# A change to a kernel

A Trainium2 kernel in Tile for eight cores. Each change is traced through the code before it is run; then its result is given, and at the end why.

## The inputs

From the reference program:

~~~python
D_MODEL = 2048
BATCH = 1
SEQ = 256
DEPTH = 1
MIX_W = D_MODEL // 2
M_HEADS = 4
M_DH = MIX_W // M_HEADS
M_CONV = 4
M_CHUNK = 128
DA_HEADS = 8
DA_DH = MIX_W // (2 * DA_HEADS)
SB_HEADS = 8
SB_DH = MIX_W // SB_HEADS
Q_BLOCK = 128
N_BRANCH = 3
D_FF = ((8 * D_MODEL // 3 + 255) // 256) * 256
FF_CONV = 3
N_MOD = 6
EPS = 1e-6
IN_SIZES = (MIX_W, MIX_W, MIX_W, MIX_W, M_HEADS, M_HEADS,
            MIX_W, MIX_W, MIX_W,
            MIX_W, MIX_W, MIX_W,
            D_MODEL, D_MODEL, D_MODEL)
N_IN = sum(IN_SIZES)
kernel_name = "hybrid_mlstm_diffattn_stickbreak_convffn"
_drawn_inputs = setup_float32
def setup_float32(seed: int = 0) -> dict:
    key = jax.random.key(0)
    ks = jax.random.split(key, 24)
    nrm = jax.random.normal
    L, D = DEPTH, D_MODEL
    return {
        "x": nrm(ks[0], (BATCH, SEQ, D), jnp.float32),
        "c": nrm(ks[1], (BATCH, D), jnp.float32),
        "w_ada": nrm(ks[2], (L, D, N_MOD * D), jnp.float32) * (0.5 * D ** -0.5),
        "b_ada": nrm(ks[3], (L, N_MOD * D), jnp.float32) * 0.02,
        "g_mix": 1.0 + 0.02 * nrm(ks[4], (L, D), jnp.float32),
        "g_ffn": 1.0 + 0.02 * nrm(ks[5], (L, D), jnp.float32),
        "w_in": nrm(ks[6], (L, D, N_IN), jnp.float32) * D ** -0.5,
        "b_gate_if": jnp.concatenate([0.1 * nrm(ks[7], (L, M_HEADS), jnp.float32),
                                      3.0 + 0.5 * nrm(ks[8], (L, M_HEADS), jnp.float32)], axis=-1),
        "w_mconv": nrm(ks[9], (L, M_CONV, 2 * MIX_W), jnp.float32) * M_CONV ** -0.5,
        "g_mout": 1.0 + 0.02 * nrm(ks[10], (L, M_HEADS, M_DH), jnp.float32),
        "g_dq": 1.0 + 0.02 * nrm(ks[11], (L, DA_DH), jnp.float32),
        "g_dk": 1.0 + 0.02 * nrm(ks[12], (L, DA_DH), jnp.float32),
        "lam_q1": 0.1 * nrm(ks[13], (L, DA_DH), jnp.float32),
        "lam_k1": 0.1 * nrm(ks[14], (L, DA_DH), jnp.float32),
        "lam_q2": 0.1 * nrm(ks[15], (L, DA_DH), jnp.float32),
        "lam_k2": 0.1 * nrm(ks[16], (L, DA_DH), jnp.float32),
        "g_dsub": 1.0 + 0.02 * nrm(ks[17], (L, 2 * DA_DH), jnp.float32),
        "w_branch": nrm(ks[18], (L, N_BRANCH, MIX_W, D), jnp.float32) * MIX_W ** -0.5,
        "w_out": nrm(ks[19], (L, D, D), jnp.float32) * D ** -0.5,
        "w_up": nrm(ks[20], (L, D, 2 * D_FF), jnp.float32) * D ** -0.5,
        "w_ffconv": nrm(ks[21], (L, FF_CONV, D_FF), jnp.float32) * FF_CONV ** -0.5,
        "w_down": nrm(ks[22], (L, D_FF, D), jnp.float32) * D_FF ** -0.5,
    }
def setup_float32(seed=0):
    import zlib
    import numpy as np
    out = dict(_drawn_inputs(seed))
    spreads = {}
    factors = {'g_mix': 8.0,
     'g_ffn': 8.0,
     'g_mout': 8.0,
     'g_dq': 8.0,
     'g_dk': 8.0,
     'lam_q1': 8.0,
     'lam_k1': 8.0,
     'lam_q2': 8.0,
     'lam_k2': 8.0,
     'g_dsub': 8.0}
    for name, (base, spread) in spreads.items():
        noise = np.random.default_rng([zlib.crc32(name.encode()), seed]).standard_normal(out[name].shape)
        drawn = base * np.exp(spread * noise) if base else spread * noise
        out[name] = __import__('jax').numpy.asarray(drawn.astype(out[name].dtype))
    for name, factor in factors.items():
        out[name] = (out[name] * factor).astype(out[name].dtype)
    return out
def setup_inputs():
    return {k: jnp.asarray(v).astype(jnp.bfloat16) for k, v in setup_float32(0).items()}
~~~

## The kernel

This version passes the check below.

~~~python
from concourse import mybir
import concourse.bass as bass
from concourse.replica_groups import get_hbm_peer
BF = mybir.dt.bfloat16
FH = mybir.dt.float16
F32 = mybir.dt.float32
AF = mybir.ActivationFunctionType
OP = mybir.AluOpType
AX = mybir.AxisListType
EPS = 1e-6
G8 = [list(range(8))]
def input_shard_spec():
    c8 = ("core_a", "core_b", "hbm")
    return {
        "w_branch": (None, None, None, c8),
        "w_out": (None, None, c8),
        "w_down": (None, c8, None),
        "w_ffconv": (None, None, c8),
    }
def kernel(tc, ins, outs):
    nc = tc.nc
    V, S, T, P, SP = nc.vector, nc.scalar, nc.tensor, nc.gpsimd, nc.sync
    out = outs[0][0]
    pid = SP.partition_id()
    pidv = V.partition_id()
    pida = S.partition_id()
    ev = pidv % 2
    pidp = P.partition_id()
    ea = pida % 2
    import contextlib
    with contextlib.ExitStack() as ctx:
        cp = ctx.enter_context(tc.sbuf_pool(name="const", bufs=1))
        ap_ = ctx.enter_context(tc.sbuf_pool(name="act", bufs=1))
        wr = ctx.enter_context(tc.sbuf_pool(name="wring", bufs=21))
        tp = ctx.enter_context(tc.sbuf_pool(name="tmp", bufs=2))
        pz = ctx.enter_context(tc.psum_pool(name="pz", bufs=4))
        pq = ctx.enter_context(tc.psum_pool(name="pq", bufs=4))
        def zt():
            return pz.tile([128, 512], F32, name="z", tag="z")
        def qt(shape=(128, 512), dt=F32):
            return pq.tile(list(shape), dt, name="q", tag="q")
        PIN = tc.keep_in_program_order
        class InOrder:
            def __getattr__(self, name):
                return lambda *a, **kw: PIN(getattr(nc.tensor, name)(*a, **kw))
        T = InOrder()
        loads = []
        after = []
        def load(o, i):
            n = o.shape[-1]
            for f in ((0, n // 2), (n // 2, n)) if n >= 1024 else ((0, n),):
                if n >= 1024:
                    load1(o[:, f[0]:f[1]], i[:, f[0]:f[1]])
                elif len(o.shape) == 3 and (o.shape[1] * n >= 2048 or n == 448):
                    m = o.shape[1] // 2
                    load1(o[:, 0:m, :], i[:, 0:m, :])
                    load1(o[:, m:, :], i[:, m:, :])
                else:
                    load1(o, i)
        def load1(o, i, eng=None):
            d = (eng or SP).dma_start(out=o, in_=i)
            while after:
                tc.add_manual_dep(
                    d.ins, after.pop().ins.name,
                    mybir.DependencyInfo(mybir.DependencyClass.Sync, mybir.DependencyReason.DATA),
                    reason="behind the gather")
            if eng is None:
                if len(loads) >= 12:
                    tc.add_manual_dep(
                        d.ins, loads[-3 if 46 < len(loads) < 74 else -4].ins.name,
                        mybir.DependencyInfo(mybir.DependencyClass.Sync, mybir.DependencyReason.DATA),
                        reason="pace")
                loads.append(d)
            return d
        def wtile(shape=(128, 8, 256)):
            return wr.tile(list(shape), BF, name="w", tag="w")
        class Halves:
            def __init__(self, a, b):
                self.t = (a, b)
            def __getitem__(self, idx):
                p_, k, c = idx
                return self.t[k // 8][p_, k % 8, c]
        w_in = ins["w_in"][0].rearrange("(k p) n -> p k n", p=128)
        w_ada = ins["w_ada"][0].rearrange("(k p) n -> p k n", p=128)
        x = ins["x"][0]
        x_r = cp.tile([128, 512], BF, name="x_r")
        SP.dma_start(out=x_r[:], in_=x[bass.ds(pid * 32, 32), :].rearrange("t (q f) -> q t f", q=4))
        def load_w(src, cols):
            ts = [wtile(), wtile()]
            col0 = 0
            for off, n in cols:
                for kk in range(2):
                    load(ts[kk][:, :, col0:col0 + n], src[:, 8 * kk:8 * kk + 8, bass.ds(off, n)])
                col0 += n
            return Halves(*ts)
        wif_r = cp.tile([128, 2, 8], BF, name="wif_r")
        wa = {}
        wa[1] = load_w(w_ada, [(pid * 256 + 2048, 256)])
        wa[0] = load_w(w_ada, [(pid * 256, 256)])
        rowA = cp.tile([128, 128], BF, name="rowA")
        NB = 48
        rowB = cp.tile([NB, 128], BF, name="rowB")
        P.memset(rowB[:], 0.0)
        R_C, R_GM, R_BA = 0, 16, 32
        R_GF, R_MC, R_FC, R_GO, R_GQ, R_GK, R_GS = 0, 16, 24, 42, 43, 44, 45
        def ld(o, i):
            S.dma_start(out=o, in_=i)
        def ldp(o, i):
            P.dma_start(out=o, in_=i)
        ld(rowA[R_C:R_C + 16, :], ins["c"][0].rearrange("(a b) -> a b", b=128))
        ld(rowA[R_BA:R_BA + 96, :], ins["b_ada"][0].rearrange("(a b) -> a b", b=128))
        ld(rowA[R_GM:R_GM + 16, :], ins["g_mix"][0].rearrange("(a b) -> a b", b=128))
        fc = ins["w_ffconv"][0]
        lamv = cp.tile([128, 4, 64], BF, name="lamv")
        bif = cp.tile([1, 2], BF, name="bif")
        def fcol(n, j, i):
            r = R_FC + 5 * j + i if i < 5 else R_FC + 15 + j
            return vb[0:n, r:r + 1]
        id32 = cp.tile([128, 128], F32, name="id32")
        P.memset(id32[:], 1.0)
        P.affine_select(out=id32[:], in_=id32[:], pattern=[[-1, 128]], compare_op=OP.is_equal, fill=0.0, base=0, channel_multiplier=1)
        idb = cp.tile([128, 128], BF, name="idb")
        V.tensor_copy(idb[:], id32[:])
        idh = cp.tile([128, 128], FH, name="idh")
        V.tensor_copy(idh[:], id32[:])
        mneg = cp.tile([128, 128], BF, name="mneg")
        P.memset(mneg[:], 0.0)
        P.affine_select(out=mneg[:], in_=mneg[:], pattern=[[-1, 128]], compare_op=OP.is_ge, fill=-1e30, base=0, channel_multiplier=1)
        mneg1 = cp.tile([128, 128], BF, name="mneg1")
        P.memset(mneg1[:], 0.0)
        P.affine_select(out=mneg1[:], in_=mneg1[:], pattern=[[-1, 128]], compare_op=OP.is_gt, fill=-1e30, base=0, channel_multiplier=1)
        one32 = cp.tile([128, 256], F32, name="one32")
        P.memset(one32[:], 1.0)
        oneb = cp.tile([128, 128], BF, name="oneb")
        P.memset(oneb[:], 1.0)
        blk = cp.tile([128, 128], F32, name="blk")
        P.memset(blk[:], 0.0)
        P.memset(blk[0:64, 0:64], 1.0)
        P.memset(blk[64:128, 64:128], 1.0)
        mod4 = cp.tile([128, 4, 32], F32, name="mod4")
        V.tensor_reduce(mod4[:, 0, :], id32[:].rearrange("p (a b) -> p b a", b=32), AX.X, OP.add)
        for a in range(1, 4):
            V.tensor_copy(mod4[:, a, :], mod4[:, 0, :])
        epsc = cp.tile([128, 1], F32, name="epsc")
        P.memset(epsc[:], EPS)
        mhalf = cp.tile([128, 2], F32, name="mhalf")
        P.memset(mhalf[:], -0.5)
        def rsq(o, i, scale):
            n = o.shape[-1]
            if n > 2:
                S.activation(o, i, AF.Ln, scale=scale, bias=epsc[:, 0:1])
                S.activation(o, o, AF.Exp, scale=-0.5)
            else:
                V.tensor_scalar(o, i, scale, EPS, OP.mult, OP.add)
                P.tensor_tensor(o, o, mhalf[:, 0:n], OP.pow)
        def silu2(o, e, y):
            S.activation(e, y, AF.Tanh, scale=0.5)
            V.scalar_tensor_tensor(o, e, 1.0, y, OP.add, OP.mult)
        ag_m1 = cp.tile([128, 8, 4], F32, name="ag_m1")
        wif8 = cp.tile([128, 8, 2, 8], BF, name="wif8")
        ag_d = cp.tile([128, 8, 256], FH, name="ag_d")
        ag_s = cp.tile([128, 8, 256], FH, name="ag_s")
        ag_m = [cp.tile([128, 8, 128], FH, name=f"ag_mm{h}") for h in range(2)]
        xTg = cp.tile([128, 8, 16, 32], FH, name="xTg")
        xg2 = xTg[:].bitcast(BF).rearrange("p r k t -> p (r k t)")
        ag_g = [xg2[:, 2048 * h:2048 * h + 2048].rearrange("p (r b f) -> p r b f", r=8, b=2) for h in range(2)]
        dqk = cp.tile([128, 2, 256], FH, name="dqk")
        sqk = cp.tile([128, 2, 256], FH, name="sqk")
        vds = cp.tile([128, 2, 2, 128], FH, name="vds")
        mqk = cp.tile([128, 2, 2, 256], FH, name="mqk")
        vmo = cp.tile([128, 2, 2, 256], FH, name="vmo")
        ag_x = [cp.tile([128, 8, 260], BF, name=f"ag_x{h}") for h in range(2)]
        shared = [t[:] for t in [ag_m1, wif8, ag_d, ag_s, *ag_m, xTg, *ag_x, dqk, sqk, vds, mqk, vmo]]
        cc = ctx.enter_context(tc.collective(replica_groups=G8, shared_outs=shared, sems=22))
        a2a = [t.rearrange("p r b f -> p r (b f)") for t in ag_g]
        fin = [t[:].bitcast(BF) for t in (ag_d, ag_s)]
        sem_i = [0]
        def gather(dst, src, pat, kind="repeat"):
            s = cc.sems[sem_i[0]]
            sem_i[0] += 1
            inc = cc.remote_dma_broadcast_einops(dst, src, remote_sem=s, **{kind: pat})
            trig = cc.last_trigger
            cc.wait_inc(s, inc, acquire=[dst])
            return trig
        def exchange(dst, src):
            s = cc.sems[sem_i[0]]
            sem_i[0] += 1
            n = 0
            for arm in tc.SwitchCoreId(engines=[mybir.EngineType.Pool], n=128):
                e = arm.logical % 2
                nb = get_hbm_peer(arm.pa)
                n = nb.peer_dma_mask.bit_count()
                cc.remote_dma(dst[:, e], src(e), remote_sem=s, pid=nb.peer_pid,
                              routing_id=nb.peer_routing_id, dma_engine_mask=nb.peer_dma_mask)
            cc.wait_inc(s, n, acquire=[dst[:]])
        ss = cp.tile([128, 2], F32, name="ss")
        xh = cp.tile([128, 512], FH, name="xh")
        PIN(V.scalar_tensor_tensor(xh[:], x_r[:], 1.0, x_r[:], OP.mult, OP.mult, accum_out=ss[:, 0:1]))
        pv = qt((128, 128), BF)
        T.transpose(pv[:], rowA[:], idb[:])
        vt = cp.tile([128, 128], F32, name="vt")
        V.tensor_copy(vt[:], pv[:])
        bad = cp.tile([128, 6, 2], F32, name="bad")
        V.tensor_copy(bad[:], vt[:, R_BA:R_BA + 96].rearrange("p (j n) -> p j n", j=6)[:, :, bass.ds(pidv * 2, 2)])
        th = tp.tile([128, 16], F32, name="thc", tag="thc")
        sc_ = cp.tile([128, 16], FH, name="sc_")
        tnh = S.activation(th[:], vt[:, R_C:R_C + 16], AF.Tanh, scale=0.5)
        with tc.issue_after(tnh.ins):
            for r, n in ((R_GQ, "g_dq"), (R_GK, "g_dk")):
                for q in range(2):
                    ld(rowB[r:r + 1, 64 * q:64 * q + 64], ins[n][:, :])
            ld(rowB[R_GS:R_GS + 1, :], ins["g_dsub"][:, :])
            ld(wif_r[:], ins["w_in"][0][bass.ds(pida * 256, 256), 4096:4104].rearrange("(a p) n -> p a n", p=128))
            hid = pida // 2
            ld(rowB[R_MC:R_MC + 8, :],
               ins["w_mconv"][0][:, bass.ds(hid * 256 + ea * 1024, 256)].rearrange("j (a b) -> j a b", b=128))
            ld(bif[:, 0:1], ins["b_gate_if"][:, bass.ds(hid, 1)])
            ld(bif[:, 1:2], ins["b_gate_if"][:, bass.ds(hid + 4, 1)])
            ld(rowB[R_GO:R_GO + 1, :], ins["g_mout"][0].flatten()[bass.ds(pida * 128, 128)].rearrange("(a b) -> a b", b=128))
        V.tensor_scalar(th[:], th[:], 1.0, 0.5, OP.add, OP.mult)
        V.tensor_tensor(sc_[:], th[:], vt[:, R_C:R_C + 16], OP.mult)
        p = qt((128, 1))
        T.matmul(p[:], mod4[:].rearrange("p a b -> p (a b)"), ss[:, 0:1], start=True, stop=True)
        rsq(ss[:, 1:2], p[:], 1.0 / 2048)
        V.tensor_scalar(xh[:], x_r[:], ss[:, 1:2], None, OP.mult)
        p = qt((128, 4, 128), FH)
        for j in range(4):
            T.transpose(p[:, j, :], xh[:, j * 128:(j + 1) * 128], idh[:])
        xts = cp.tile([128, 4, 4, 32], FH, name="xts")
        for q in range(4):
            V.tensor_copy(xts[:, q, :, :], p[:, :, 32 * q:32 * q + 32])
        sendx = gather(xTg[:], xts[:].rearrange("p q j t -> p (q j) t"), "R p k t -> S p R k t")
        def ada(w, ps, j0):
            for b in range(2):
                for k in range(16):
                    T.matmul(ps[:, j0 + b:j0 + b + 1], w[:, k, b * 128:(b + 1) * 128], sc_[:, k:k + 1], start=(k == 0), stop=(k == 15))
        pm = qt((128, 4))
        ada(wa[1], pm, 0)
        ada(wa[0], pm, 2)
        m1 = cp.tile([128, 4], F32, name="m1")
        V.tensor_tensor(m1[:, 0:2], pm[:, 0:2], bad[:, 1, :], OP.add)
        m1op = V.tensor_tensor(m1[:, 2:4], pm[:, 2:4], bad[:, 0, :], OP.add)
        gather(ag_m1[:], m1[:], "R p f -> S p R f")
        with tc.issue_after(cc.last_trigger.ins):
            ldp(rowB[R_GF:R_GF + 16, :], ins["g_ffn"][0].rearrange("(a b) -> a b", b=128))
            ldp(rowB[R_FC:R_FC + 15, :], fc[:, 0:640].rearrange("j (a b) -> j a b", b=128))
            ldp(rowB[R_FC + 15:R_FC + 18, 0:64], fc[:, 640:704])
            for i, n in enumerate(("lam_q1", "lam_k1", "lam_q2", "lam_k2")):
                ldp(lamv[:, i, :], ins[n][0].partition_broadcast(128))
            x_own = cp.tile([128, 2, 256], BF, name="x_own")
            ldp(x_own[:], x[:, bass.ds(pidp * 256, 256)].rearrange("(c p) n -> p c n", p=128))
        a1 = cp.tile([128, 8, 2], F32, name="a1")
        V.scalar_tensor_tensor(a1[:], ag_m1[:, :, 0:2], 1.0, vt[:, R_GM:R_GM + 16].rearrange("p (r b) -> p r b", b=2), OP.add, OP.mult)
        hTs = [ap_.tile([128, 4, 256], FH, name=f"hT{i}", tag=f"b8a{i}") for i in range(4)]
        for k in range(16):
            o = hTs[k // 4][:, k % 4, :].rearrange("p (r t) -> p r t", r=8)
            b = k % 2
            if k % 3 != 2:
                V.tensor_scalar(o, xTg[:, :, k, :], a1[:, k // 2, b:b + 1], ag_m1[:, k // 2, 2 + b:3 + b], OP.mult, OP.add)
            else:
                S.activation(o, xTg[:, :, k, :], AF.Identity, scale=a1[:, k // 2, b:b + 1], bias=ag_m1[:, k // 2, 2 + b:3 + b])
        after.append(m1op)
        gather(wif8[:], wif_r[:], "R p a n -> S p R a n")
        pj, pe_ = pid // 2, pid % 2
        wU = {}
        for u, off, st_ in (("mqk", 0, 1024), ("mvo", 2048, 1024), ("dqk", 4104, 1024), ("sqk", 7176, 1024), ("dsv", 6152, 3072)):
            wU[u] = load_w(w_in, [(pj * 256 + pe_ * st_ + off, 256)])
        wg = [load_w(w_in, [(pid * 256 + 10248 + 2048 * j, 256)]) for j in range(3)]
        wb = []
        wbr = ins["w_branch"][0].rearrange("j (k p) n -> p j k n", p=128)
        for j in (1, 0, 2):
            t = wtile()
            load(t[:], wbr[:, j, :, :])
            wb.append(t)
        wov = ins["w_out"][0].rearrange("(k p) n -> p k n", p=128)
        wo_t = [wtile(), wtile()]
        for kk in range(2):
            load(wo_t[kk][:], wov[:, 8 * kk:8 * kk + 8, :])
        wo = Halves(*wo_t)
        for j in (2, 4, 3):
            wa[j] = load_w(w_ada, [(pid * 256 + 2048 * j, 256)])
        w_up = ins["w_up"][0].rearrange("(k p) (g n) -> p k g n", p=128, g=2)
        wup = []
        for g in range(2):
            wup.append(Halves(wtile(), wtile()))
        for kk in range(2):
            for g in range(2):
                load(wup[g].t[kk][:], w_up[:, 8 * kk:8 * kk + 8, g, bass.ds(pid * 704, 256)])
        wur = [[], []]
        for kk in range(4):
            for g in range(2):
                t = wtile((128, 4, 512) if g == 0 else (128, 4, 448))
                load(t[:, :, 0:448], w_up[:, 4 * kk:4 * kk + 4, g, bass.ds(pid * 704 + 256, 448)])
                wur[g].append(t)
        wdn = []
        for q in range(6):
            t = wtile((128, 2048))
            n = 128 if q < 5 else 64
            load(t[0:n, :], ins["w_down"][0][q * 128:q * 128 + n, :])
            wdn.append(t)
        wa[5] = load_w(w_ada, [(pid * 256 + 2048 * 5, 256)])
        def feat_mm(w, apart=True):
            zz = zt()
            for b in range(2):
                if b and apart:
                    zz = zt()
                for k in range(16):
                    T.matmul(zz[:, b * 256:b * 256 + 256], w[:, k, b * 128:(b + 1) * 128], hTs[k // 4][:, k % 4, :], start=(k == 0), stop=(k == 15))
                yield zz
        def tok_mm(w):
            zz = zt()
            for c in range(2):
                for k in range(16):
                    T.matmul(zz[:, c * 256:c * 256 + 256], hTs[k // 4][:, k % 4, c * 128:(c + 1) * 128], w[:, k, :], start=(k == 0), stop=(k == 15))
                yield zz
        def sel(n, m):
            return bass.ds(ev * n, m), bass.ds(n - ev * n, m)
        sc2v = cp.tile([128, 2], F32, name="sc2v")
        V.memset(sc2v[:, 0:1], float(128 ** -0.5))
        V.memset(sc2v[:, 1:2], 1.0)
        esel = cp.tile([128, 2], F32, name="esel")
        V.tensor_copy(esel[:, 1:2], sc2v[:, bass.ds(ev, 1)])
        snd_d = cp.tile([128, 256], FH, name="snd_d")
        snd_s = cp.tile([128, 256], FH, name="snd_s")
        snd_v = cp.tile([128, 2, 128], FH, name="snd_v")
        qd = cp.tile([128, 2, 256], FH, name="qd")
        V.memset(qd[:], 0.0)
        Em = cp.tile([128, 2, 256], F32, name="Em")
        fl = cp.tile([128, 2], F32, name="fl")
        def mlstm_gates():
            pg = qt((128, 2, 2))
            for c in range(2):
                for k in range(16):
                    T.matmul(pg[:, c, :], hTs[k // 4][:, k % 4, c * 128:(c + 1) * 128], wif[:, k, :], start=(k == 0), stop=(k == 15))
            gcol = cp.tile([128, 2, 2], F32, name="gcol")
            V.tensor_copy(gcol[:], pg[:])
            yield
            pr = qt((128, 512))
            for g in range(2):
                for c in range(2):
                    T.matmul(pr[0:1, g * 256 + c * 128:g * 256 + c * 128 + 128], gcol[:, c, g:g + 1], id32[:], start=True, stop=True)
            bif32 = cp.tile([1, 2], F32, name="bif32")
            PIN(V.tensor_copy(bif32[:], bif[:]))
            gr = ap_.tile([1, 8, 256], F32, name="gr", tag="b8b")
            V.tensor_scalar(gr[:, 0, :], pr[0:1, 0:256], bif32[:, 0:1], None, OP.add)
            V.tensor_scalar(gr[:, 1, :], pr[0:1, 256:512], bif32[:, 1:2], None, OP.add)
            S.activation(gr[:, 2, :], gr[:, 1, :], AF.Abs)
            S.activation(gr[:, 2, :], gr[:, 2, :], AF.Exp, scale=-1.0)
            yield
            PIN(S.activation(gr[:, 2, :], gr[:, 2, :], AF.Ln, bias=1.0))
            V.scalar_tensor_tensor(gr[:, 2, :], gr[:, 1, :], 0.0, gr[:, 2, :], OP.min, OP.subtract)
            V.tensor_tensor_scan(gr[:, 3, :], one32[0:1, :], gr[:, 2, :], 0.0, OP.mult, OP.add)
            V.tensor_tensor(gr[:, 4, :], gr[:, 0, :], gr[:, 3, :], OP.subtract)
            V.tensor_tensor_scan(gr[:, 5, :], gr[:, 4, :], gr[:, 4, :], 0.0, OP.max, OP.max)
            V.tensor_scalar(gr[:, 6, :], gr[:, 5, :], -1.0, None, OP.mult)
            V.tensor_tensor(gr[:, 7, :], gr[:, 6, :], gr[:, 3, :], OP.subtract)
            yield
            pb = qt((128, 512))
            T.matmul(pb[:, 0:256], one32[0:1, 0:128], gr[:, 6, :], start=True, stop=True)
            for i, r in enumerate((4, 7)):
                for c in range(2):
                    T.matmul(pb[:, 256 + 2 * i + c:257 + 2 * i + c], gr[:, r, c * 128:(c + 1) * 128], one32[0:1, 0:1], start=True, stop=True)
            gc = cp.tile([128, 4], F32, name="gc")
            V.tensor_copy(gc[:], pb[:, 256:260])
            S.activation(fl[:], gc[:, 2:4], AF.Exp)
            for c in range(2):
                V.tensor_scalar(Em[:, c, c * 128:256], pb[:, c * 128:256], gc[:, c:c + 1], 0.0, OP.add, OP.min)
                S.activation(Em[:, c, c * 128:256], Em[:, c, c * 128:256], AF.Exp)
                P.affine_select(out=Em[:, c, c * 128:c * 128 + 128], in_=Em[:, c, c * 128:c * 128 + 128], pattern=[[1, 128]], compare_op=OP.is_ge, fill=0.0, base=0, channel_multiplier=-1)
        gg = mlstm_gates()
        zm = [zt(), zt()]
        for k in range(16):
            for b in range(2):
                T.matmul(zm[b][:, 0:256], wU["mqk"][:, k, b * 128:(b + 1) * 128], hTs[k // 4][:, k % 4, :], start=(k == 0), stop=(k == 15))
        def conv_m(zz, b):
            y = tp.tile([128, 256], F32, name="y", tag="cv")
            base = R_MC + b
            z0 = zz[:, 0:256]
            PIN(V.tensor_scalar(y[:], z0, vb[:, base + 6:base + 7], None, OP.mult))
            for sft in range(1, 4):
                j = 3 - sft
                V.scalar_tensor_tensor(y[:, sft:256], z0[:, 0:256 - sft], vb[:, base + 2 * j:base + 2 * j + 1], y[:, sft:256], OP.mult, OP.add)
            t_ = tp.tile([128, 256], F32, name="t_", tag="cv2")
            S.activation(t_[:], y[:], AF.Tanh, scale=0.5)
            V.scalar_tensor_tensor(mqk[:, bass.ds(ev, 1), b, :], t_[:], 1.0, y[:], OP.add, OP.mult)
        pv = qt((128, 128), BF)
        T.transpose(pv[:, 0:NB], rowB[:], idb[0:NB, 0:NB])
        vb = cp.tile([128, NB], F32, name="vb")
        PIN(V.tensor_copy(vb[:], pv[:, 0:NB]))
        wif = cp.tile([128, 16, 2], BF, name="wif")
        hv = pidv // 2
        PIN(V.tensor_copy(wif[:, :, 0:1], wif8[:].rearrange("p r a n -> p (r a) n")[:, :, bass.ds(hv, 1)]))
        PIN(V.tensor_copy(wif[:, :, 1:2], wif8[:].rearrange("p r a n -> p (r a) n")[:, :, bass.ds(hv + 4, 1)]))
        for b in range(2):
            conv_m(zm[b], b)
        exchange(mqk, lambda e: mqk[:, e])
        g_o = tok_mm(wU["mvo"])
        zo = next(g_o)
        next(gg, None)
        next(g_o)
        next(gg, None)
        S.copy(vmo[:, bass.ds(ea, 1), :, :].rearrange("p a c n -> p (a c n)"), zo[:])
        exchange(vmo, lambda e: vmo[:, e])
        zd = zt()
        for k in range(16):
            for b in range(2):
                T.matmul(zd[:, b * 256:b * 256 + 256], wU["dqk"][:, k, b * 128:(b + 1) * 128], hTs[k // 4][:, k % 4, :], start=(k + b == 0), stop=(k + b == 16))
        next(gg, None)
        gk8 = cp.tile([128, 2], F32, name="gk8")
        V.tensor_scalar(gk8[:, 0:1], vb[:, R_GQ:R_GQ + 1], 0.125, None, OP.mult)
        V.tensor_copy(gk8[:, 1:2], vb[:, R_GK:R_GK + 1])
        V.tensor_copy(esel[:, 0:1], gk8[:, bass.ds(ev, 1)])
        sqr = tp.tile([128, 512], F32, name="sqr", tag="f2k")
        S.activation(sqr[:], zd[:], AF.Square)
        g_s = feat_mm(wU["sqk"], apart=False)
        zs = next(g_s)
        pr = qt()
        for i in range(2):
            T.matmul(pr[:, 256 * i:256 * i + 256], blk[:], sqr[:, 256 * i:256 * i + 256], start=True, stop=True)
        rsd = tp.tile([128, 512], F32, name="rsd", tag="f2k")
        rsq(rsd[:], pr[:], 1.0 / 64)
        next(gg, None)
        next(g_s)
        own, oth = sel(256, 256)
        sqf = sqk[:].rearrange("p a t -> p (a t)")
        dqf = dqk[:].rearrange("p a t -> p (a t)")
        V.scalar_tensor_tensor(snd_d[:], zd[:, oth], esel[:, 0:1], rsd[:, oth], OP.mult, OP.mult)
        V.scalar_tensor_tensor(dqf[:, own], zd[:, own], esel[:, 0:1], rsd[:, own], OP.mult, OP.mult)
        exchange(dqk, lambda e: snd_d[:])
        V.tensor_scalar(snd_s[:], zs[:, oth], esel[:, 1:2], None, OP.mult)
        V.tensor_scalar(sqf[:, own], zs[:, own], esel[:, 1:2], None, OP.mult)
        exchange(sqk, lambda e: snd_s[:])
        class Ordered:
            def __init__(self, eng):
                self.eng = eng
            def __getattr__(self, name):
                return lambda *a, **kw: PIN(getattr(self.eng, name)(*a, **kw))
        VO, SO, PO = Ordered(V), Ordered(S), Ordered(P)
        def rsq_small(o, i, scale):
            VO.tensor_scalar(o, i, scale, EPS, OP.mult, OP.add)
            PO.tensor_tensor(o, o, mhalf[:, 0:o.shape[-1]], OP.pow)
        def gather_o(dst, src, pat):
            return gather(dst, src, pat)
        lj = tp.tile([128, 2, 64], F32, name="lj", tag="lj")
        ls = cp.tile([128, 4], F32, name="ls")
        for i in range(2):
            VO.scalar_tensor_tensor(lj[:, i, :], lamv[:, 2 * i, :], 1.0, lamv[:, 2 * i + 1, :], OP.mult, OP.mult, accum_out=ls[:, i:i + 1])
        gs8 = cp.tile([128, 1], F32, name="gs8")
        VO.tensor_scalar(gs8[:], vb[:, R_GS:R_GS + 1], 0.8, None, OP.mult)
        sg = cp.tile([128, 3, 2, 256], FH, name="sg")
        def gate_half(j, h, b, zz):
            for k in range(16):
                T.matmul(zz[:, b * 128:b * 128 + 128], wg[j][:, k, b * 128:(b + 1) * 128], hTs[k // 4][:, k % 4, h * 128:(h + 1) * 128],
                         start=(k == 0), stop=(k == 15))
            if b:
                SO.activation(sg[:, j, :, h * 128:h * 128 + 128], zz[:, 0:256].rearrange("p (b f) -> p b f", b=2), AF.Tanh, scale=0.5)
        def gates():
            for j, h in ((0, 0), (1, 0), (2, 0), (0, 1), (1, 1), (2, 1)):
                zz = zt()
                for b in range(2):
                    gate_half(j, h, b, zz)
                    yield
        gt = gates()
        def fill(n):
            for _ in range(n):
                next(gt, None)
        wT = cp.tile([128, 2, 256], FH, name="wT")
        for c in range(2):
            ps = qt((128, 256))
            for b in range(2):
                T.matmul(ps[:, c * 128:256], mqk[:, 1, b, c * 128:(c + 1) * 128], mqk[:, 0, b, c * 128:256], start=(b == 0), stop=(b == 1))
            VO.scalar_tensor_tensor(wT[:, c, c * 128:256], ps[:, c * 128:256], 1.0 / 64, Em[:, c, c * 128:256], OP.mult, OP.mult)
        gmo = cp.tile([128, 2, 128], F32, name="gmo")
        SO.activation(gmo[:], vmo[:, 1, :, bass.ds(ea * 128, 128)], AF.Tanh, scale=0.5)
        SO.activation(ls[:, 2:4], ls[:, 0:2], AF.Exp)
        nlam = cp.tile([128, 1], F32, name="nlam")
        VO.tensor_scalar(gmo[:], gmo[:], 0.5, 0.5, OP.mult, OP.add)
        VO.scalar_tensor_tensor(nlam[:], ls[:, 3:4], -0.2, ls[:, 2:3], OP.add, OP.subtract)
        g_v = tok_mm(wU["dsv"])
        zv = next(g_v)
        omT = cp.tile([128, 256], FH, name="omT")
        hms, pns = [], []
        ms = tp.tile([128, 8], F32, name="ms", tag="ms")
        for c in range(2):
            pn = qt((128, 257))
            for i in range(c + 1):
                T.matmul(pn[:, 0:256], wT[:, i, c * 128:(c + 1) * 128], vmo[:, 0, i, :], start=(i == 0), stop=(i == c))
            for i in range(c + 1):
                T.matmul(pn[:, 256:257], wT[:, i, c * 128:(c + 1) * 128], oneb[:, 0:1], start=(i == 0), stop=(i == c))
            VO.tensor_scalar(ms[:, c:c + 1], pn[:, 256:257], -1.0, fl[:, c:c + 1], OP.mult, OP.max)
            VO.tensor_scalar(ms[:, c:c + 1], pn[:, 256:257], ms[:, c:c + 1], None, OP.max)
            pns.append(pn)
        VO.reciprocal(ms[:, 2:4], ms[:, 0:2])
        VO.tensor_copy(qd[0:64, 0, :], dqk[0:64, 0, :])
        VO.tensor_copy(qd[64:128, 1, :], dqk[64:128, 0, :])
        kd = dqk[:, 1, :]
        psd, sts, pes = [], [], []
        for c in range(2):
            nk = 128 * (c + 1)
            ps = (qt() if c == 0 else zt())[:, 0:2 * nk].rearrange("p (m n) -> p m n", m=2)
            for m in range(2):
                T.matmul(ps[:, m, :], qd[:, m, c * 128:(c + 1) * 128], kd[:, 0:nk], start=True, stop=False)
                T.matmul(ps[:, m, nk - 128:nk], idb[:], mneg[:], start=False, stop=True)
            psd.append(ps)
            sts.append(cp.tile([128, 8], F32, name=f"st{c}"))
        next(g_v)
        VO.tensor_reduce(sts[0][:, 0:2], psd[0], AX.X, OP.max, negate=True)
        VO.tensor_reduce(sts[1][:, 0:2], psd[1], AX.X, OP.max, negate=True)
        def d_exp(c):
            nk = 128 * (c + 1)
            pe = tp.tile([128, 2, 256], F32, name="pe", tag="f2k")
            for m in range(2):
                SO.activation(pe[:, m, 0:nk], psd[c][:, m, :], AF.Exp, bias=sts[c][:, m:m + 1], accum_out=sts[c][:, 2 + m:3 + m])
            pes.append(pe)
        def d_weights(c):
            nk, st, pe = 128 * (c + 1), sts[c], pes[c]
            VO.reciprocal(st[:, 4:6], st[:, 2:4])
            VO.tensor_tensor(st[:, 6:7], st[:, 5:6], nlam[:], OP.mult)
            a0 = tp.tile([128, 256], F32, name="a0", tag="f1k")
            VO.tensor_scalar(a0[:, 0:nk], pe[:, 0, 0:nk], st[:, 4:5], None, OP.mult)
            ah = tp.tile([128, 256], FH, name="ah", tag="ahd")
            VO.scalar_tensor_tensor(ah[:, 0:nk], pe[:, 1, 0:nk], st[:, 6:7], a0[:, 0:nk], OP.mult, OP.add)
            return ah
        d_exp(0)
        d_exp(1)
        for c in range(2):
            jk = tp.tile([128, 256], F32, name="jk2", tag="f1k")
            SO.activation(jk[:], pns[c][:, 0:256], AF.Square, scale=ms[:, 2 + c:3 + c], accum_out=ms[:, 4 + c:5 + c])
        rsq_small(ms[:, 6:8], ms[:, 4:6], 1.0 / 256)
        ahs = [d_weights(0), d_weights(1)]
        pss = qt((128, 384))
        for c in range(2):
            T.matmul(pss[:, 128 * c:128 + 256 * c], sqk[:, 0, c * 128:(c + 1) * 128], sqk[:, 1, 0:128 + 128 * c], start=(c == 0), stop=False)
            T.matmul(pss[:, 256 * c:128 + 256 * c], idb[:], mneg1[:], start=False, stop=(c == 1))
        ab = tp.tile([128, 384], F32, name="ab", tag="f2k")
        SO.activation(ab[:], pss[:], AF.Abs)
        SO.activation(ab[:], ab[:], AF.Exp, scale=-1.0)
        own, oth = sel(128, 128)
        zv3 = zv[:].rearrange("p (c n) -> p c n", c=2)
        SO.copy(snd_v[:], zv3[:, :, bass.ds(128 - ea * 128, 128)])
        SO.copy(vds[:, bass.ds(ea, 1), :, :].rearrange("p a c n -> p (a c) n"), zv3[:, :, bass.ds(ea * 128, 128)])
        exchange(vds, lambda e: snd_v[:])
        SO.activation(ab[:], ab[:], AF.Ln, bias=1.0)
        VO.tensor_tensor(ms[:, 6:8], ms[:, 6:8], ms[:, 2:4], OP.mult)
        for c in range(2):
            hm = tp.tile([128, 128], FH, name="hm", tag="h512m")
            VO.scalar_tensor_tensor(hm[:], pns[c][:, bass.ds(ev * 128, 128)], ms[:, 6 + c:7 + c], gmo[:, c, :], OP.mult, OP.mult)
            hms.append(hm)
        fill(1)
        aTd = cp.tile([128, 3, 128], FH, name="aTd")
        pT = qt((128, 3, 128), FH)
        for c in range(2):
            for i in range(c + 1):
                T.transpose(pT[:, c + i, :], ahs[c][:, 128 * i:128 * i + 128], idh[:])
        VO.tensor_copy(aTd[:], pT[:])
        fill(1)
        for c in range(2):
            pt = qt((128, 128), FH)
            T.transpose(pt[:], hms[c][:], idh[:])
            VO.tensor_scalar(omT[:, c * 128:(c + 1) * 128], pt[:], vb[:, R_GO:R_GO + 1], None, OP.mult)
            gather_o(ag_m[c][:], omT[:, c * 128:(c + 1) * 128], "R p f -> S p R f")
        spl = tp.tile([128, 384], F32, name="spl", tag="spl")
        VO.scalar_tensor_tensor(spl[:], pss[:], 0.0, ab[:], OP.max, OP.add)
        sfx = tp.tile([128, 384], F32, name="sfx", tag="sfx")
        for c in range(2):
            lo, hi = 128 * c, 128 + 256 * c
            VO.tensor_tensor_scan(sfx[:, lo:hi][:, ::-1], one32[:, 0:hi - lo], spl[:, lo:hi][:, ::-1], 0.0, OP.mult, OP.add)
        VO.tensor_tensor(spl[:], pss[:], sfx[:], OP.subtract)
        ahs_ = tp.tile([128, 384], FH, name="ahs", tag="ahs")
        SO.activation(ahs_[:], spl[:], AF.Exp)
        fill(2)
        po = qt((128, 256))
        for c in range(2):
            for i in range(c + 1):
                T.matmul(po[:, c * 128:c * 128 + 128], aTd[:, c + i, :], vds[:, 0, i, :], start=(i == 0), stop=(i == c))
        st = tp.tile([128, 4], F32, name="std", tag="std")
        for c in range(2):
            jk = tp.tile([128, 128], F32, name="jk", tag="f1k")
            SO.activation(jk[:], po[:, c * 128:c * 128 + 128], AF.Square, accum_out=st[:, c:c + 1])
        rsq_small(st[:, 2:4], st[:, 0:2], 1.0 / 128)
        ons = []
        for c in range(2):
            on = tp.tile([128, 128], FH, name="on", tag="h512")
            VO.tensor_scalar(on[:], po[:, c * 128:c * 128 + 128], st[:, 2 + c:3 + c], None, OP.mult)
            ons.append(on)
        fill(2)
        aTs = cp.tile([128, 3, 128], FH, name="aTs")
        pT = qt((128, 3, 128), FH)
        for i in range(3):
            T.transpose(pT[:, i, :], ahs_[:, 128 * i:128 * i + 128], idh[:])
        VO.tensor_copy(aTs[:], pT[:])
        fill(1)
        odT = cp.tile([128, 256], FH, name="odT")
        pt = qt((128, 256), FH)
        for c in range(2):
            T.transpose(pt[:, c * 128:c * 128 + 128], ons[c][:], idh[:])
        VO.tensor_scalar(odT[:], pt[:], gs8[:, 0:1], None, OP.mult)
        gather_o(ag_d[:], odT[:], "R p f -> S p R f")
        osT = cp.tile([128, 256], FH, name="osT")
        po = qt((128, 256))
        T.matmul(po[:, 0:128], vds[:, 1, 0, :], aTs[:, 0, :], start=True, stop=True)
        T.matmul(po[:, 128:256], vds[:, 1, 0, :], aTs[:, 1, :], start=True, stop=False)
        T.matmul(po[:, 128:256], vds[:, 1, 1, :], aTs[:, 2, :], start=False, stop=True)
        SO.copy(osT[:], po[:])
        trig_s = gather_o(ag_s[:], osT[:], "R p f -> S p R f")
        fill(2)
        x1T = cp.tile([128, 2, 256], F32, name="x1T")
        def branch(h):
            hsl = slice(h * 128, (h + 1) * 128)
            mg = tp.tile([128, 2, 128], BF, name="mg", tag="mg")
            acc = tp.tile([128, 3, 2, 128], F32, name="acc", tag="acc", bufs=1)
            for j, (w, src, g) in enumerate(((wb[1], ag_m[h], 0), (wb[0], ag_d, 1), (wb[2], ag_s, 2))):
                py = zt()
                for b in range(2):
                    for k in range(8):
                        rhs = src[:, k, hsl] if j else src[:, k, :]
                        T.matmul(py[:, b * 128:(b + 1) * 128], w[:, k, b * 128:(b + 1) * 128], rhs, start=(k == 0), stop=(k == 7))
                V.scalar_tensor_tensor(acc[:, j], sg[:, g, :, hsl], 1.0, py[:, 0:256].rearrange("p (b f) -> p b f", b=2), OP.add, OP.mult)
                if j == 1:
                    V.tensor_tensor(acc[:, 0], acc[:, 0], acc[:, 1], OP.add)
                if j < 2:
                    yield
            V.tensor_tensor(mg[:], acc[:, 0], acc[:, 2], OP.add)
            gather(ag_g[h], mg[:], "R p b f -> S p R b f")
        for _ in branch(0):
            pass
        fill(3)
        dmy = cp.tile([128, 1], F32, name="dmy")
        SO.activation(dmy[:], epsc[:], AF.Silu)
        xoT = cp.tile([128, 2, 256], F32, name="xoT")
        p = qt((128, 2, 256), BF)
        for b in range(2):
            for c in range(2):
                T.transpose(p[:, b, c * 128:(c + 1) * 128], x_own[:, c, b * 128:(b + 1) * 128], idb[:])
        S.copy(xoT[:], p[:])
        x1o = cp.tile([128, 2, 256], F32, name="x1o")
        m2 = cp.tile([128, 6], F32, name="m2")
        gfo = cp.tile([128, 2], F32, name="gfo")
        V.tensor_copy(gfo[:], vb[:, bass.ds(pidv * 2 + R_GF, 2)])
        pm = qt((128, 4))
        ada(wa[2], pm, 0)
        ada(wa[4], pm, 2)
        V.tensor_tensor(m2[:, 4:6], pm[:, 0:2], bad[:, 2, :], OP.add)
        V.tensor_scalar(m2[:, 4:6], m2[:, 4:6], 0.5, None, OP.mult)
        V.tensor_tensor(m2[:, 0:2], pm[:, 2:4], bad[:, 4, :], OP.add)
        V.scalar_tensor_tensor(m2[:, 0:2], m2[:, 0:2], 1.0, gfo[:], OP.add, OP.mult)
        def out_mm(h, b):
            py = zt()
            for k in range(16):
                T.matmul(py[:, 0:128], wo[:, k, b * 128:(b + 1) * 128], ag_g[h][:, k // 2, k % 2, :], start=(k == 0), stop=(k == 15))
            return py
        def out_x1(h, pys):
            hsl = slice(h * 128, (h + 1) * 128)
            xs = tp.tile([128, 260], BF, name="xs", tag="xs")
            sx = tp.tile([128, 2, 128], BF, name="sx", tag="sx")
            for b in range(2):
                VO.scalar_tensor_tensor(x1T[:, b, hsl], pys[b][:, 0:128], m2[:, 4 + b:5 + b], xoT[:, b, hsl], OP.mult, OP.add)
                S.activation(sx[:, b, :], x1T[:, b, hsl], AF.Square)
            for b in range(2):
                VO.tensor_scalar(xs[:, b * 129:b * 129 + 128], x1T[:, b, hsl], m2[:, b:b + 1], None, OP.mult)
            return xs, sx
        def out_send(h, xs, sx):
            pc = qt((128, 1))
            for b in range(2):
                T.matmul(pc[:], sx[:, b, :], oneb[:, 0:1], start=(b == 0), stop=(b == 1))
            VO.tensor_copy(xs[:, 0:258].rearrange("p (b f) -> p b f", b=2)[:, :, 128], m2[:, 2:4])
            VO.tensor_copy(xs[:, 258:259], pc[:])
            VO.tensor_tensor(xs[:, 259:260], pc[:], xs[:, 258:259], OP.subtract)
            gather(ag_x[h][:], xs[:], "R p f -> S p R f")
        def own_rows(h):
            pt = qt((128, 256))
            for b in range(2):
                T.transpose(pt[:, b * 128:(b + 1) * 128], x1T[:, b, h * 128:(h + 1) * 128], id32[:])
            S.copy(x1o[:, h, :], pt[:])
        gps = [ap_.tile([128, 2, 258], F32, name=f"gp{i}", tag=f"b8a{i}") for i in range(3)]
        for g in gps:
            V.memset(g[:, :, 0:2], 0.0)
        bc = cp.tile([128, 12], F32, name="bc")
        rbs, acts = [], []
        def prep_a(h):
            rc = tp.tile([128, 2], F32, name="rc", tag="rc")
            VO.tensor_reduce(rc[:, 0:1], ag_x[h][:, :, 258:260], AX.XY, OP.add)
            rsq_small(rc[:, 0:1], rc[:, 0:1], 1.0 / 2048)
            dg = tp.tile([128, 128], F32, name="dg", tag="f1k")
            VO.tensor_scalar(dg[:], id32[:], rc[:, 0:1], None, OP.mult)
            acts.append(tp.tile([128, 6, 128], BF, name="actf", tag="actf"))
            return dg
        def prep_b(dg):
            pr = qt((128, 128))
            T.matmul(pr[:], one32[:, 0:128], dg[:], start=True, stop=True)
            rb = tp.tile([128, 128], F32, name="rb", tag="rb")
            VO.tensor_copy(rb[:], pr[:])
            rbs.append(rb)
        def gate(h, i0, pg, ns):
            o = h * 128
            gp = gps[i0 // 2]
            hid = []
            for j, n in enumerate(ns):
                w = 2 if n == 128 else 1
                i = i0 + j
                if h == 0:
                    VO.tensor_copy(bc[:, 2 * i:2 * i + w], pg[j][:, 0:129 * w].rearrange("p (g f) -> p g f", g=w)[:, :, 128])
                hd = tp.tile([128, 2, 128], F32, name="hd", tag="hd", bufs=4)
                VO.tensor_tensor(hd[:, 0:w, :], pg[j][:, 0:129 * w].rearrange("p (g f) -> p g f", g=w)[:, :, 0:128],
                                rbs[h][:].unsqueeze(1).to_broadcast([128, w, 128]), OP.mult)
                S.activation(gp[0:n, j, 2 + o:2 + o + 128], hd[0:n, 0, :], AF.Identity, bias=bc[0:n, 2 * i:2 * i + 1])
                hid.append(hd)
            while late:
                late.pop(0)()
            yield
            for j, n in enumerate(ns):
                i = i0 + j
                cv = tp.tile([128, 128], F32, name="cvf", tag="cvf")
                S.activation(cv[0:n, :], gp[0:n, j, o + 2:o + 130], AF.Copy, scale=fcol(n, 2, i))
                VO.scalar_tensor_tensor(cv[0:n, :], gp[0:n, j, o + 1:o + 129], fcol(n, 1, i), cv[0:n, :], OP.mult, OP.add)
                VO.scalar_tensor_tensor(cv[0:n, :], gp[0:n, j, o:o + 128], fcol(n, 0, i), cv[0:n, :], OP.mult, OP.add)
                sl = tp.tile([128, 128], F32, name="slf", tag="slf")
                S.activation(sl[0:n, :], cv[0:n, :], AF.Silu)
                if n == 128:
                    u, b = hid[j][:, 1, :], bc[:, 2 * i + 1:2 * i + 2]
                else:
                    u, b = hid[j][64:128, 0, :], bc[64:128, 2 * i:2 * i + 1]
                late.append(lambda n=n, i=i, u=u, b=b, sl=sl: VO.scalar_tensor_tensor(acts[h][0:n, i, :], u, b, sl[0:n, :], OP.add, OP.mult))
        def flush():
            while late:
                late.pop(0)()
        late = []
        def up_mm(q, h, pg, ks):
            nw = 129 if h == 0 else 128
            for k in ks:
                if q == 0:
                    lhs = [wup[g][:, k, 128 * i:128 * i + 128] for i in range(2) for g in range(2)]
                elif q == 1:
                    lhs = [wur[g][k // 4][:, k % 4, 128 * i:128 * i + 128] for i in range(2) for g in range(2)]
                else:
                    lhs = [wur[g][k // 4][:, k % 4, 256:384] for g in range(2)] + [wur[0][k // 4][:, k % 4, 384:512]]
                rhs = ag_x[h][:, k // 2, 129 * (k % 2):129 * (k % 2) + nw]
                for n, l in enumerate(lhs):
                    T.matmul(pg[n // 2][:, 129 * (n % 2):129 * (n % 2) + nw], l, rhs, start=(k == 0 and n % 2 == 0),
                             stop=(k == 15 and (n % 2 == 1 or n == len(lhs) - 1)))
        def up_a(q, h):
            pg = [zt(), zt()]
            up_mm(q, h, pg, range(8))
            return pg
        def up_g(q, h, pg):
            g = gate(h, 2 * q, pg, (128, 128) if q < 2 else (128, 64))
            next(g)
            return lambda: next(g, None)
        def up(q, h):
            pg = up_a(q, h)
            up_mm(q, h, pg, range(8, 16))
            up_g(q, h, pg)()
        def down(h, t, p, ss=(0, 4)):
            pd = zt()[:].rearrange("p (s f) -> p s f", s=4)[:, 0:ss[1] - ss[0]]
            for i in range(6):
                nn = 128 if i < 5 else 64
                w = wdn[i][0:nn, 1024 * t:1024 * t + 1024].rearrange("p (s f) -> p s f", s=4)[:, ss[0]:ss[1], 128 * p:128 * p + 128]
                T.matmul(pd, acts[h][0:nn, i, :], w, start=(i == 0), stop=(i == 5))
            return pd
        ybs = []
        def last(h, p0, n):
            src = a2a[h][:, :, p0:p0 + n] if n == 256 else a2p[p0 // 128]
            if h == 0:
                pf = tp.tile([128, 256], F32, name="pf", tag="hd", bufs=4)
                VO.tensor_reduce(pf[:], src.rearrange("p r f -> p f r"), AX.X, OP.add)
            else:
                pf = qt((128, n))
                for r in range(8):
                    T.matmul(pf[:], idb[:], src[:, r, :], start=(r == 0), stop=(r == 7))
            yo = tp.tile([128, 256], F32, name="yo", tag="hd", bufs=4)
            VO.tensor_tensor(yo[:, 0:n], pf[:], g2b[:, p0:p0 + n], OP.mult)
            yb = tp.tile([128, 256], BF, name="yb", tag="yb")
            ybs.append(VO.tensor_tensor(yb[:, 0:n], yo[:, 0:n], x1o[:, h, p0:p0 + n], OP.add))
            dst = fin[h] if n == 256 else fip[p0 // 128]
            gather(dst, yb[:, 0:n], "R p f -> S p R f")
            return lambda: SP.dma_start(out=out[h * 128:(h + 1) * 128, :].rearrange("p (r f) -> p r f", r=8)[:, :, p0:p0 + n], in_=dst)
        br = branch(1)
        o0 = out_x1(0, [out_mm(0, 0), out_mm(0, 1)])
        next(br)
        pm = qt((128, 2))
        ada(wa[3], pm, 0)
        V.tensor_tensor(m2[:, 2:4], pm[:], bad[:, 3, :], OP.add)
        out_send(0, *o0)
        next(br)
        own_rows(0)
        next(br, None)
        dg0 = prep_a(0)
        p00 = up_a(0, 0)
        up_mm(0, 0, p00, range(8, 12))
        prep_b(dg0)
        up_mm(0, 0, p00, range(12, 16))
        pys = [out_mm(1, 0), out_mm(1, 1)]
        g00 = up_g(0, 0, p00)
        o1 = out_x1(1, pys)
        p20, p10 = [qt(), qt()], [zt(), zt()]
        def rest(kk, eng=PO):
            eng.tensor_copy(wur[0][kk][:, :, 448:512], wur[1][kk][:, :, 384:448])
            up_mm(1, 0, p10, range(4 * kk, 4 * kk + 4))
            if kk == 3:
                gs.append(up_g(1, 0, p10))
            up_mm(2, 0, p20, range(4 * kk, 4 * kk + 4))
        gs = []
        out_send(1, *o1)
        own_rows(1)
        rest(0, VO)
        g00()
        with tc.issue_after(cc.last_trigger.ins):
            dg1 = prep_a(1)
        p01 = up_a(0, 1)
        up_mm(0, 1, p01, range(8, 12))
        prep_b(dg1)
        up_mm(0, 1, p01, range(12, 16))
        up_g(0, 1, p01)()
        for kk in range(1, 4):
            rest(kk)
        gs[0]()
        up_g(2, 0, p20)()
        up(1, 1)
        up(2, 1)
        flush()
        copies = [V.tensor_copy, S.copy]
        a2p = [ag_g[1].rearrange("p r b f -> p (r b f)")[:, 1024 * p:1024 * p + 1024].rearrange("p (r f) -> p r f", r=8) for p in range(2)]
        fip = [fin[1].rearrange("p r f -> p (r f)")[:, 1024 * p:1024 * p + 1024].rearrange("p (r f) -> p r f", r=8) for p in range(2)]
        snd = ap_.tile([128, 2048], BF, name="snd", tag="b8b")
        pds = [zt() for n in range(4)]
        for i in range(6):
            nn = 128 if i < 5 else 64
            for n in range(4):
                T.matmul(pds[n][:], acts[0][0:nn, i, :], wdn[i][0:nn, n * 512:(n + 1) * 512], start=(i == 0), stop=(i == 5))
        for n in range(4):
            copies[n % 2](snd[:, n * 512:(n + 1) * 512], pds[n][:])
        gather(a2a[0], snd[:].rearrange("p (s f) -> p s f", s=8), "R p S f -> S p R f", kind="rearrange")
        pg2 = qt((128, 2))
        ada(wa[5], pg2, 0)
        g2c = cp.tile([128, 2], F32, name="g2c")
        V.tensor_tensor(g2c[:], pg2[:], bad[:, 5, :], OP.add)
        g2b = cp.tile([128, 256], F32, name="g2b")
        dgs = []
        for b in range(2):
            dg = tp.tile([128, 128], F32, name="dg", tag="f1k")
            V.tensor_scalar(dg[:], id32[:], g2c[:, b:b + 1], None, OP.mult)
            dgs.append(dg)
        for p in range(2):
            snd = ap_.tile([128, 8, 128], BF, name="snd1", tag=("b8c", "b8b")[p])
            for t in range(2):
                if (p, t) == (1, 1):
                    pd = down(1, t, p, (0, 2))
                    SO.copy(snd[:, 4:6], pd)
                    pd = down(1, t, p, (2, 4))
                    VO.tensor_copy(snd[:, 6:8], pd)
                    continue
                pd = down(1, t, p)
                if (p, t) == (0, 1):
                    SO.copy(snd[:, 4 * t:4 * t + 4], pd)
                else:
                    VO.tensor_copy(snd[:, 4 * t:4 * t + 2], pd[:, 0:2])
                    SO.copy(snd[:, 4 * t + 2:4 * t + 4], pd[:, 2:4])
            gather(a2p[p], snd[:], "R p S f -> S p R f", kind="rearrange")
            if p == 0:
                pg2 = qt((128, 256))
                for b in range(2):
                    T.matmul(pg2[:, b * 128:b * 128 + 128], one32[:, 0:128], dgs[b][:], start=True, stop=True)
                SO.copy(g2b[:], pg2[:])
                store = last(0, 0, 256)
        st0 = last(1, 0, 128)
        d = store()
        tc.add_manual_dep(d.ins, ybs[-1].ins.name,
                          mybir.DependencyInfo(mybir.DependencyClass.Sync, mybir.DependencyReason.DATA), reason="behind the exchange")
        st0()
        last(1, 128, 128)()
~~~

## The check

Each version is built for the chip and then run in the instruction-level simulator with its race detector on. The run must end, and the outputs must be finite and agree with the reference within bounds. A version can fail by a data race, a semaphore race, a deadlock, NaN or inf, wrong values, a read of memory that it has not written, or a refusal by the build. The simulator fills memory that was never written with NaN and refuses most reads of bytes that still belong to an earlier tile. Tile gives a tile its slot at its first write; tiles of one tag take their slots in the order in which the code first writes them, while other ready work may be reordered; a deadlock over slots is found when the kernel is built.

## Change 1, to the kernel above

~~~diff
--- before.py
+++ after.py
@@ -424,11 +424,11 @@
         own, oth = sel(256, 256)
         sqf = sqk[:].rearrange("p a t -> p (a t)")
         dqf = dqk[:].rearrange("p a t -> p (a t)")
-        V.scalar_tensor_tensor(snd_d[:], zd[:, oth], esel[:, 0:1], rsd[:, oth], OP.mult, OP.mult)
-        V.scalar_tensor_tensor(dqf[:, own], zd[:, own], esel[:, 0:1], rsd[:, own], OP.mult, OP.mult)
+        PIN(V.scalar_tensor_tensor(snd_d[:], zd[:, oth], esel[:, 0:1], rsd[:, oth], OP.mult, OP.mult))
+        PIN(V.scalar_tensor_tensor(dqf[:, own], zd[:, own], esel[:, 0:1], rsd[:, own], OP.mult, OP.mult))
         exchange(dqk, lambda e: snd_d[:])
-        V.tensor_scalar(snd_s[:], zs[:, oth], esel[:, 1:2], None, OP.mult)
-        V.tensor_scalar(sqf[:, own], zs[:, own], esel[:, 1:2], None, OP.mult)
+        PIN(V.tensor_scalar(snd_s[:], zs[:, oth], esel[:, 1:2], None, OP.mult))
+        PIN(V.tensor_scalar(sqf[:, own], zs[:, own], esel[:, 1:2], None, OP.mult))
         exchange(sqk, lambda e: snd_s[:])
         class Ordered:
             def __init__(self, eng):
@@ -532,7 +532,7 @@
         for c in range(2):
             T.matmul(pss[:, 128 * c:128 + 256 * c], sqk[:, 0, c * 128:(c + 1) * 128], sqk[:, 1, 0:128 + 128 * c], start=(c == 0), stop=False)
             T.matmul(pss[:, 256 * c:128 + 256 * c], idb[:], mneg1[:], start=False, stop=(c == 1))
-        ab = tp.tile([128, 384], F32, name="ab", tag="f2k")
+        ab = tp.tile([128, 384], F32, name="ab", tag="spl")
         SO.activation(ab[:], pss[:], AF.Abs)
         SO.activation(ab[:], ab[:], AF.Exp, scale=-1.0)
         own, oth = sel(128, 128)
@@ -546,7 +546,7 @@
             hm = tp.tile([128, 128], FH, name="hm", tag="h512m")
             VO.scalar_tensor_tensor(hm[:], pns[c][:, bass.ds(ev * 128, 128)], ms[:, 6 + c:7 + c], gmo[:, c, :], OP.mult, OP.mult)
             hms.append(hm)
-        fill(1)
+        fill(2)
         aTd = cp.tile([128, 3, 128], FH, name="aTd")
         pT = qt((128, 3, 128), FH)
         for c in range(2):
@@ -566,9 +566,7 @@
             lo, hi = 128 * c, 128 + 256 * c
             VO.tensor_tensor_scan(sfx[:, lo:hi][:, ::-1], one32[:, 0:hi - lo], spl[:, lo:hi][:, ::-1], 0.0, OP.mult, OP.add)
         VO.tensor_tensor(spl[:], pss[:], sfx[:], OP.subtract)
-        ahs_ = tp.tile([128, 384], FH, name="ahs", tag="ahs")
-        SO.activation(ahs_[:], spl[:], AF.Exp)
-        fill(2)
+        fill(1)
         po = qt((128, 256))
         for c in range(2):
             for i in range(c + 1):
@@ -583,7 +581,9 @@
             on = tp.tile([128, 128], FH, name="on", tag="h512")
             VO.tensor_scalar(on[:], po[:, c * 128:c * 128 + 128], st[:, 2 + c:3 + c], None, OP.mult)
             ons.append(on)
-        fill(2)
+        ahs_ = tp.tile([128, 384], FH, name="ahs", tag="ahs")
+        SO.activation(ahs_[:], spl[:], AF.Exp)
+        fill(1)
         aTs = cp.tile([128, 3, 128], FH, name="aTs")
         pT = qt((128, 3, 128), FH)
         for i in range(3):
~~~

### Trace

1. The hunks in order.
 - Hunk 1: four V instructions that write `snd_d`, `dqf`, `snd_s` and `sqf` are wrapped in `PIN`; operands and shapes stay.
 - Hunk 2: `ab` (128x384 F32, 1536 bytes per partition) moves from tag "f2k" to tag "spl" of `tp`.
 - Hunk 3: the fill after `hms` goes from 1 to 2.
 - Hunk 4: `ahs_` and its Exp leave this place, and `fill(2)` becomes `fill(1)`.
 - Hunk 5: `fill(2)` after `ons` is replaced by the `ahs_` tile, its Exp and `fill(1)`. The fills drive the generator `gt`, with tag "z" banks, `wg` and `sg`.

2. Can the pins of hunk 1 form a cycle? `snd_d` needs `zd`, `esel` and `rsd`. `zd` is finished before `feat_mm(wU["sqk"])` is started, `esel[:, 0:1]` is written from `gk8` above, and `rsd` comes from `rsq(rsd[:], pr[:], 1.0 / 64)`. `zs` is complete after the second `next(g_s)`. All of the producers stand earlier in the code than the pinned instructions, and the following `VO` work stands later. Program order is therefore compatible with these dependencies. Operands are as before: one PSUM tensor plus one SBUF tensor, or one PSUM tensor.

3. Does `ab` in tag "spl" collide with `spl`? `tp` has bufs=2, so the tag has two slots of 1536 bytes. `ab` is written first (Abs) and takes one; `spl` is first written by `VO.scalar_tensor_tensor(spl[:], pss[:], 0.0, ab[:], OP.max, OP.add)` and takes the other. No third tile carries the tag, so neither waits for a release. The tag's size was already 1536 bytes, so no space is added. In "f2k" the tiles are now `sqr`, `rsd`, `pe`, `pe`; the two `pe` reuse the first two, which are read before. Nothing is left open here.

4. Does the moved Exp still precede its reader, and does its input survive? `spl` is last written by the subtract of `sfx`, above. Between there and the new place stand `po`, the Square activations, `rsq_small` and `on`; none writes `spl`. `T.transpose(pT[:, i, :], ahs_[:, 128 * i:128 * i + 128], idh[:])` comes after the Exp. The S order changes only from Exp-then-Square to Square-then-Exp, and the Squares read `po`, which does not depend on `ahs_`. The order holds.

5. Do the altered fills still exhaust `gates()`? The generator walks six pairs: (0,0), (1,0), (2,0), (0,1), (1,1), (2,1), with b = 0 and 1 in each, and yields after every `gate_half`. It takes 12 `next` calls to run all twelve halves. The only caller is `fill`, through `next(gt, None)`.
 - Before: 1 + 1 + 2 + 2 + 1 + 2 + 3 = 12.
 - After: 2 + 1 + 1 + 1 + 1 + 2 + 3 = 11.

6. By hand: call 1 runs (0,0) b=0; call 2 runs (0,0) b=1 and writes `sg[:, 0, :, 0:128]`. Call 6 runs (2,0) b=1, so all of half 0 is ready before `branch(0)`, which comes after 8 calls. `fill(3)` makes calls 9, 10 and 11: (1,1) b=0, (1,1) b=1, (2,1) b=0. Call 12, (2,1) b=1, never comes. No later line advances `gt`.

7. What is lost? Under `if b:` the missing half holds the only `SO.activation(sg[:, j, :, h * 128:h * 128 + 128], ...)` for j=2, h=1. So `sg[:, 2, :, 128:256]` has no writer, for both b rows. `sg` is a `cp` tile with bufs=1, and no memset covers it.

8. Is that region read? `br = branch(1)` sets hsl to 128:256. At its third trip (w = `wb[2]`, g = 2) `V.scalar_tensor_tensor(acc[:, j], sg[:, g, :, hsl], 1.0, py...)` reads `sg[:, 2, :, 128:256]`, when `next(br, None)` runs. These bytes were never written; the simulator holds NaN there. From there they would pass into `acc`, `mg`, `ag_g[1]` and the second half of the tokens.

9. Does the abandoned half also block a slot? The last `zz` is written by (2,1) b=0 and never read. It can be released after its 16 matmuls, so the four "z" slots keep turning. A deadlock is not indicated.

10. Ranking: the pins, the tag change and the moved Exp close by steps 2 to 4. The missing twelfth advance is certain on every schedule and every core. The first thing met should be the third multiply-add of `branch(1)`, which reads the unwritten quarter of gate 2; NaN in the outputs would be its consequence. The forecast is a failure by a read of memory never written.

Verdict before the run: it reads memory that it has not written, or goes out of bounds (chance of passing: 3 in 100).

### Result

The version read memory that it had not written, or went out of bounds.

~~~text
concourse.bass_interp.WorkerFailure: Worker process crashed during simulation: 1 (exit code 1), 2 (exit code 1), 3 (exit code 1), 4 (exit code 1), 5 (exit code 1), 6 (exit code 1), 7 (exit code 1), 8 (exit code 1)
Worker 1 raised RuntimeError: Attempt to read data for sbuf tensor sg_1259 (id: 126) accessed memory that's uninitialized
(The other workers' errors are in this exception's `raised`, and on stderr.)
~~~

## Trying a fix

Steps 5 to 8 found this fault: the uninitialized tensor `sg_1259` in Worker 1's message is the tile `sg`, left partly unwritten because the fills make 11 advances instead of 12. Restoring one advance after the moved Exp brings the total back to 12.

~~~diff
--- before.py
+++ after.py
@@ -584,5 +584,5 @@
         ahs_ = tp.tile([128, 384], FH, name="ahs", tag="ahs")
         SO.activation(ahs_[:], spl[:], AF.Exp)
-        fill(1)
+        fill(2)
         aTs = cp.tile([128, 3, 128], FH, name="aTs")
         pT = qt((128, 3, 128), FH)
~~~

The fills become 2 + 1 + 1 + 2 + 1 + 2 + 3 = 12, so the last half of gate 2 is written before `branch(1)` reads it. After the patched line the running count is 6, as in the passing version, so later "z" tiles keep their order. The remaining risk is a fault hidden by this one, in the new "spl" sharing or the pins; both looked sound, and no space is added. Chance of passing: 93 in 100.

The patched version passed the check.

The pass confirms that the twelfth advance closes the read; the patched version was not run on a chip. The patch cures the fault. It gives up the change's cut from 2 to 1 after `ons`; `fill(2)` in place of `fill(1)` after `VO.tensor_copy(aTs[:], pT[:])` would also make 12. The pins, the "spl" tag and the moved Exp passed together; no run tested one of them alone.

## Why change 1 failed

The deciding rule, a write before the read, comes from the code and the message. Before the change the fills made exactly the 12 advances that `gates()` needs, with none to spare; no memset of `sg` stood behind them. A chip would be harmed too: nothing in the code writes those bytes, so the gate of the third branch would take whatever SBUF held, for the second 128 tokens (not run).

The trace in hindsight. The forecast was right, and by the real cause: steps 5 to 8 decided it, and their counts hold when recounted. Two details are false, without effect on the verdict. Step 10 speaks of a quarter of gate 2, but `sg[:, 2, :, 128:256]` is half of `sg[:, 2]`. Step 4 says that the S order changes only between Exp and Square, but the Exp also falls behind the Tanh of (1,0), which the fourth call emits before the Squares; that Tanh touches neither `spl` nor `ahs_`. The patched version keeps the pins, the "spl" tag of `ab` and the moved Exp and passes, which supports steps 2 to 4 in the check; the failing run alone did not show them. Step 9's freedom from deadlock is borne out, since the build reached simulation.

To carry over. Where a change redistributes calls that advance a generator of deferred work, add up the advances against its yields, and check that the last piece is emitted before the code that reads its output.
